# A change to a kernel

A Trainium2 kernel in Tile. Each change is traced through the code before it is run; then its result is given, and at the end why.

## The inputs

From the reference program:

~~~python
D_MODEL = 2048
BATCH = 1
SEQ = 256
DEPTH = 1
GDN_HEADS = 8
GDN_HEAD_DIM = 128
GDN_WIDTH = GDN_HEADS * GDN_HEAD_DIM
CONV_WIDTH = 4
GDN_CHUNK = 64
MOBA_HEADS = 8
MOBA_HEAD_DIM = 128
MOBA_WIDTH = MOBA_HEADS * MOBA_HEAD_DIM
MOBA_BLOCK = 256
MOBA_TOPK = 3
MOBA_QCHUNK = 128
NORM_EPS = 1e-6
NEG_INF = -1e30
SPLITS = (3 * GDN_WIDTH, GDN_WIDTH, GDN_HEADS, GDN_HEADS, 3 * MOBA_WIDTH, MOBA_WIDTH, D_MODEL, D_MODEL)
IN_WIDTH = 3 * GDN_WIDTH + GDN_WIDTH + 2 * GDN_HEADS + 3 * MOBA_WIDTH + MOBA_WIDTH + 2 * D_MODEL
kernel_name = "hybrid_gdn_moba_gated_merge"
_drawn_inputs = setup_inputs
def setup_inputs(seed: int = 0) -> dict:
    key = jax.random.key(seed)
    ks = jax.random.split(key, 12)
    f32 = jnp.float32
    x = jax.random.normal(ks[0], (BATCH, SEQ, D_MODEL), f32)
    pre_norm_w = 1.0 + 0.05 * jax.random.normal(ks[1], (DEPTH, D_MODEL), f32)
    w_in = jax.random.normal(ks[2], (DEPTH, D_MODEL, IN_WIDTH), f32) * (D_MODEL ** -0.5)
    conv_w = jax.random.normal(ks[3], (DEPTH, CONV_WIDTH, 3 * GDN_WIDTH), f32) * (CONV_WIDTH ** -0.5)
    a_log = jnp.log(jax.random.uniform(ks[4], (DEPTH, GDN_HEADS), f32, minval=1.0, maxval=16.0))
    dt = jnp.exp(jax.random.uniform(ks[5], (DEPTH, GDN_HEADS), f32, minval=np.log(1e-3), maxval=np.log(1e-1)))
    dt_bias = dt + jnp.log(-jnp.expm1(-dt))
    gdn_norm_w = 1.0 + 0.05 * jax.random.normal(ks[6], (DEPTH, GDN_HEAD_DIM), f32)
    w_branch_a = jax.random.normal(ks[7], (DEPTH, GDN_WIDTH, D_MODEL), f32) * (GDN_WIDTH ** -0.5)
    w_branch_b = jax.random.normal(ks[8], (DEPTH, MOBA_WIDTH, D_MODEL), f32) * (MOBA_WIDTH ** -0.5)
    w_out = jax.random.normal(ks[9], (DEPTH, D_MODEL, D_MODEL), f32) * (D_MODEL ** -0.5)
    post_norm_w = 1.0 + 0.05 * jax.random.normal(ks[10], (DEPTH, D_MODEL), f32)
    return {"x": x, "pre_norm_w": pre_norm_w, "w_in": w_in, "conv_w": conv_w, "a_log": a_log,
            "dt_bias": dt_bias, "gdn_norm_w": gdn_norm_w, "w_branch_a": w_branch_a,
            "w_branch_b": w_branch_b, "w_out": w_out, "post_norm_w": post_norm_w}
def setup_inputs(seed=0):
    import zlib
    import numpy as np
    out = dict(_drawn_inputs(seed))
    spreads = {}
    factors = {}
    for name, (base, spread) in spreads.items():
        noise = np.random.default_rng([zlib.crc32(name.encode()), seed]).standard_normal(out[name].shape)
        drawn = base * np.exp(spread * noise) if base else spread * noise
        out[name] = __import__('jax').numpy.asarray(drawn.astype(out[name].dtype))
    for name, factor in factors.items():
        out[name] = (out[name] * factor).astype(out[name].dtype)
    return out
~~~

## The kernel

This version passes the check below. Parts that the changes do not touch are left out, as marked.

~~~python
from contextlib import ExitStack
import concourse.bass as bass
import concourse.tile as tile
from concourse import mybir
from concourse.masks import make_identity
from concourse._compat import with_exitstack
F32 = mybir.dt.float32
F32R = mybir.dt.float32r
BF16 = mybir.dt.bfloat16
AF = mybir.ActivationFunctionType
ALU = mybir.AluOpType
AX = mybir.AxisListType
P = 128
EPS = 1e-6
NEG = -1e30
WARM = 2
WARM2 = 1
STATS = 1, 2, 4, 5
PG_WAIT = 3.5
PGT_WAIT = 1
D_WAIT = 6.5
SC_WAIT = 4
T_WAIT = (5, 4, 4, 4)
M_WAIT = 2
W_WAIT = 5
L_WAIT = 6
LC_WAIT = 5.5
INV = (0.56, 2)
SLOW = 8
V_WAIT1 = 3
V_WAIT2 = 6
SV_WAIT = 1
OS_WAIT = 3
A_WAIT1 = 1.5
A_WAIT2 = 1.5
A_WAIT3 = 5
A_WAIT4 = 1
G_WAIT = (4, 5)
ORDER = (
    "q0 mv0 zg0 q1 kq2 kq3 zg1 v0 v1 v2 ga0 zm0 zm1 mv1 v3 mk0 mk1 mk2 mk3 ga1 ga2 ua0 ua1"
).split()
class Halves:
    def __init__(self, *halves):
        self.halves = halves
    def __getitem__(self, i):
        p, k, *rest = i
        n = self.halves[0].shape[1]
        first = k.start if isinstance(k, slice) else k
        o = first // n * n
        k = slice(k.start - o, k.stop - o) if isinstance(k, slice) else k - o
        return self.halves[first // n][(p, k, *rest)]
class Queue:
    def __init__(self):
        self.items = []
        self.wait = 0.0
    def add(self, gen):
        self.items.append(gen)
    def tick(self):
        self.wait -= 0.5
        while self.items and self.wait <= 1e-6:
            try:
                self.wait += next(self.items[0])
            except StopIteration:
                self.items.pop(0)
        if not self.items:
            self.wait = 0.0
    def drain(self):
        while self.items:
            self.tick()
@with_exitstack
# ... lines 71 to 85 left out
):
    nc = tc.nc
    B, S, D = x.shape
    NT = S // P
    KT = D // P
    H = a_log.shape[1]
    HD = gdn_norm_w.shape[1]
    GW = H * HD
    NTAP = conv_w.shape[1]
    assert B == 1 and NT == 2 and HD == P and H == 8
    xf = x.rearrange("b s d -> (b s) d")
    of = out.rearrange("b s d -> (b s) d")
# ... lines 98 to 100 left out
    wo = w_out.rearrange("o d f -> (o d) f")
    CQ, CK, CV, CZ = 0, GW, 2 * GW, 3 * GW
    CMQ = 4 * GW + 2 * H
    CMK, CMV, CMZ = CMQ + GW, CMQ + 2 * GW, CMQ + 3 * GW
    CGA = CMQ + 4 * GW
    CGB = CGA + D
    cst = ctx.enter_context(tc.tile_pool(name="cst", bufs=1))
    big = ctx.enter_context(tc.tile_pool(name="big", bufs=1))
    wraw = ctx.enter_context(tc.tile_pool(name="wraw", bufs=3))
    wspl = ctx.enter_context(tc.tile_pool(name="wspl", bufs=3))
    wk = ctx.enter_context(tc.tile_pool(name="wk", bufs=2))
    dram = ctx.enter_context(tc.tile_pool(name="dram", bufs=1, space=bass.MemoryType.DRAM))
    early = ExitStack()
    wf = early.enter_context(tc.tile_pool(name="wf", bufs=8))
    acc = ctx.enter_context(tc.tile_pool(name="acc", bufs=4, space=bass.MemoryType.PSUM))
    aux = ctx.enter_context(tc.tile_pool(name="aux", bufs=4, space=bass.MemoryType.PSUM))
    def acc_tile(name):
        return acc.tile([P, 512], F32, tag="acc", name=name)
    def aux_tile(name):
        return aux.tile([P, 512], F32, tag="aux", name=name)
    gq, vq, mq = Queue(), Queue(), Queue()
    aq, bq = Queue(), Queue()
    after = [0]
    extra = []
    held = []
    def tick():
        after[0] -= 0.5
        for q in (gq, vq, mq, *(() if held else (aq, bq)), *extra):
            q.tick()
    pin = tc.keep_in_program_order
    def mm(*args, **kwargs):
        return pin(nc.tensor.matmul(*args, **kwargs))
    def tr(*args):
        return pin(nc.tensor.transpose(*args))
    NCV = 3 * GW // P
    nba = 2 * H
    ZG = (0, 348, 696, GW + nba)
    ZW, ZBA = ZG[3] - ZG[2], GW - ZG[2]
    nrow = cst.tile([KT, P], F32, name="nrow")
    rawk = [big.tile([P, KT // 2, 512], F32, tag=f"g{i}", name=f"rawf_k{i}") for i in range(2)]
    ones = cst.tile([P, P], F32, name="ones")
    nc.vector.memset(ones, 1.0)
    warm = aux_tile("warm")
    for i in range(WARM):
        mm(warm[:, :P], ones, ones, start=True, stop=True)
    pfirst = [acc_tile(f"a_k0_{m}") for m in range(4)]
    zeros = rawk[1][:, KT // 2 - 1]
    nc.vector.memset(zeros, 0.0)
    mm(pfirst[0], ones, zeros, start=True, stop=False)
    nc.scalar.dma_start(rawk[0][:, 0, :P], w_in[:P, CK : CK + P])
    nc.scalar.dma_start(nrow, pre_norm_w.rearrange("o (k p) -> (o k) p", p=P))
    prow = big.tile([P, P], F32, tag="ga", name="prow")
    xall = big.tile([P, NT, D], F32, tag="u1", name="x")
    xs = [xall[:, t, :] for t in range(NT)]
    for c in range(KT // 2):
        for t in range(NT):
            cs = slice(c * 256, (c + 1) * 256)
            nc.sync.dma_start(xs[t][:, cs], xf[t * P : (t + 1) * P, cs])
        for k in range(2 * c, 2 * c + 2):
            c0 = 0 if k else P
            nc.sync.dma_start(rawk[k // 8][:, k % 8, c0:], w_in[k * P : (k + 1) * P, CK + c0 : CK + 512])
    ident = cst.tile([P, P], F32, name="ident")
    make_identity(nc, ident)
    rstd = cst.tile([P, NT], F32, name="rstd")
    epst = cst.tile([P, 1], F32, name="epst")
    nc.vector.memset(epst, EPS)
    pin(nc.scalar.copy(rstd, epst.to_broadcast([P, NT])))
    nc.vector.memset(prow, 0.0)
    nc.sync.dma_start(prow[0 : NTAP * NCV, :], conv_w.rearrange("o t (m p) -> (o t m) p", p=P))
    nc.sync.dma_start(prow[NTAP * NCV : NTAP * NCV + 1, :], gdn_norm_w)
    adrow = cst.tile([1, nba], F32, name="adrow")
    nc.sync.dma_start(adrow[:, :H], a_log)
    nc.sync.dma_start(adrow[:, H:], dt_bias)
    mask_t = cst.tile([P, P], F32, name="mask_t")
# ... lines 175 to 178 left out
    tri_u = cst.tile([P, P], F32, name="tri_u")
# ... lines 180 to 183 left out
    mask_m = cst.tile([P, 2 * P], F32, name="mask_m")
# ... lines 185 to 194 left out
    xps = [cst.tile([P, NTAP - 1 + S], F32, name=f"xp_{i}") for i in range(3)]
# ... lines 196 to 199 left out
    def split(raw, shape, name):
        splits[0] += 1
        pool = fourth[0] if fourth and splits[0] % 4 == 0 else wspl
        hi = pool.tile(shape, F32R, tag="hi", name=f"hi_{name}")
        lo = pool.tile(shape, F32R, tag="lo", name=f"lo_{name}")
        nc.scalar.copy(hi, raw)
        nc.vector.tensor_tensor(lo, raw, hi.bitcast(F32), op=ALU.subtract)
        return hi, lo
    ncol = cst.tile([P, KT], F32, name="ncol")
    hT = Halves(*(big.tile([P, KT // 2, 2 * S], F32R, tag=f"hT{i}", name=f"hT_{i}") for i in range(2)))
    ssx = cst.tile([P, NT, 4], F32, name="ssx")
    def turn(c):
        pts = [aux_tile(f"hTp_{c}_{i}") for i in range(1 if c else 2)]
        pts = [pts[0][:, :S], pts[-1][:, S:]]
        for k in range(2):
            for t in range(NT):
                f = (2 * c + k) * P
                tr(pts[k][:, t * P : (t + 1) * P], xs[t][:, f : f + P], ident)
        return pts
    def turned(c, pt):
        hi = wspl.tile([P, 2, 512], F32R, tag="hi", name=f"hi_k0_{c}")
        lo = wspl.tile([P, 2, 512], F32R, tag="lo", name=f"lo_k0_{c}")
        for i in range(2):
            k = 2 * c + i
            pr, raw = pt[i], rawk[k // 8][:, k % 8]
            begin = 0 if k else P
            if k == 0:
                pin(nc.scalar.copy(hi[:, i, :P], raw[:, :P]))
                pin(nc.vector.tensor_tensor(lo[:, i, :P], raw[:, :P], hi[:, i, :P].bitcast(F32), op=ALU.subtract))
            pin(nc.scalar.activation(hT[:, k, :S], pr, AF.Copy, scale=ncol[:, k : k + 1]))
            pin(nc.scalar.copy(hi[:, i, begin:], raw[:, begin:]))
            pin(
                nc.vector.scalar_tensor_tensor(
                    hT[:, k, S:], pr, ncol[:, k : k + 1], hT[:, k, :S].bitcast(F32), op0=ALU.mult, op1=ALU.subtract
                )
            )
            pin(
                nc.vector.tensor_tensor(
                    lo[:, i, begin:], raw[:, begin:], hi[:, i, begin:].bitcast(F32), op=ALU.subtract
                )
            )
            parts.append((hi[:, i], lo[:, i]))
    def stats(c):
        cs = slice(c * 512, (c + 1) * 512)
        for t in range(NT):
            j0 = wk.tile([P, 512], BF16, tag="jy", name=f"jx_{c}_{t}")
            if t == 0:
                pin(nc.scalar.activation(j0, xs[t][:, cs], AF.Square, accum_out=ssx[:, t, c : c + 1]))
            else:
                pin(
                    nc.vector.scalar_tensor_tensor(
                        j0, xs[t][:, cs], 1.0, xs[t][:, cs], op0=ALU.mult, op1=ALU.mult, accum_out=ssx[:, t, c : c + 1]
                    )
                )
    nrstd = cst.tile([P, NT], F32, name="nrstd")
    qscale = cst.tile([P, NT], F32, name="qscale")
    dgs = [wf.tile([P, P], F32, tag="f256", name=f"dg_{t}") for t in range(NT)]
    def root():
        pin(nc.scalar.activation(rstd, rstd, AF.Sqrt, bias=epst, scale=1.0 / D))
    def factors():
        pin(nc.vector.reciprocal(rstd, rstd))
        pin(nc.vector.tensor_scalar_mul(nrstd, rstd, -1.0))
        pin(nc.vector.tensor_scalar_mul(qscale, rstd, float(HD) ** -0.5))
        for t in range(NT):
            pin(nc.vector.tensor_scalar_mul(dgs[t], ident, rstd[:, t : t + 1]))
    parts = []
    def first_products(k, part):
        for m in range(4):
            ms, pt = slice(m * P, (m + 1) * P), pfirst[m]
            if (k, m) == (0, 0):
                if part == 0:
# ... lines 271 to 274 left out
            elif part == 0:
                mm(pt, parts[k][0][:, ms], hT[:, k, :], start=(k == 0), stop=False)
            else:
                mm(pt[:, :S], parts[k][1][:, ms], hT[:, k, :S], start=False, stop=(k == KT - 1))
    pnc = aux_tile("pnc")
    tr(pnc[:, :KT], nrow, ident[:KT, :KT])
    pin(nc.vector.tensor_copy(ncol, pnc[:, :KT]))
    pt = turn(0)
    for i in range(WARM2):
        mm(warm[:, :P], ones, ones, start=True, stop=True)
    turned(0, pt)
    for c in range(KT // 2):
        for i, part in ((0, 0), (0, 1), (1, 0), (1, 1)):
            if (i, part) == ((1, 0), (0, 1), (0, 0), (0, 1))[min(c, 3)] and 2 * c + 2 < KT:
                if c < 3 or c % 2:
                    pts = [turn(c + 1 + j) for j in range(1 if c < 3 else 2)]
                if c == STATS[-1] + 1:
                    factors()
                turned(c + 1, pts.pop(0))
                if c == STATS[-1]:
                    root()
            if (i, part) == (0, c < 2) and c in STATS:
                stats(STATS.index(c))
                if c == STATS[-1]:
                    pin(nc.vector.tensor_reduce(rstd, ssx, axis=AX.X, op=ALU.add))
            first_products(2 * c + i, part)
    rrow = cst.tile([P, S], F32, name="rrow")
    prr = aux_tile("prr")
    for t in range(NT):
        mm(prr[:, t * P : (t + 1) * P], ones, dgs[t], start=True, stop=True)
    nc.vector.tensor_copy(rrow, prr[:, :S])
    pcol = cst.tile([P, P], F32, name="pcol")
    pcp = aux_tile("pcp")
    tr(pcp[:, :P], prow, ident)
    mm(pcp[:, P : P + nba], ones[0:1, :], adrow, start=True, stop=True)
    nc.vector.tensor_copy(pcol, pcp[:, :P])
    nad = cst.tile([P, nba], F32, name="nad")
    nc.vector.tensor_copy(nad, pcp[:, P : P + nba])
    na, dtb = nad[:, :H], nad[:, H:]
    def proj_t(col, name):
        pts = [acc_tile(f"a_{name}_{m}") for m in range(2)]
        for kb in range(2):
            raw = wraw.tile([P, 8, 256], F32, tag="raw", name=f"raw_{name}_{kb}")
# ... lines 318 to 333 left out
    def proj_n(w, col, stat, nk, name, width=512, bank=acc_tile):
        pts = [bank(f"a_{name}_{t}")[:, :width] for t in range(NT)]
        for kb in range(nk // 4):
            raw = wraw.tile([P, 4, width], F32, tag="raw", name=f"raw_{name}_{kb}")
            nc.sync.dma_start(raw, w[kb * 512 : (kb + 1) * 512, col : col + width].rearrange("(k p) c -> p k c", p=P))
            for u in range(2):
                hi, lo = split(raw[:, 2 * u : 2 * u + 2, :], [P, 2, width], f"{name}_{kb}_{u}")
                for kk in range(2):
                    k = kb * 4 + u * 2 + kk
                    for t in range(NT):
                        sh = stat[:, k, t * P : (t + 1) * P]
                        sl = stat[:, k, S + t * P : S + (t + 1) * P]
                        mm(pts[t], sh, hi[:, kk, :], start=(k == 0), stop=False)
                        mm(pts[t], sh, lo[:, kk, :], start=False, stop=False)
                        mm(pts[t], sl, hi[:, kk, :], start=False, stop=(k == nk - 1))
                    tick()
        return pts
    beta = cst.tile([P, NT, H], F32, name="beta")
    gcol = cst.tile([P, NT, H], F32, name="gcol")
    gx = cst.tile([P, H], F32, name="gx")
    dec = big.tile([P, H, 3 * P], F32, tag="u1", name="dec")
# ... lines 355 to 357 left out
    def decays():
        pbt = [pt[:, ZBA:ZW] for pt in pzg]
        zz = cst.tile([P, NT, H], F32, name="zz")
        sp = cst.tile([P, NT, H], F32, name="sp")
# ... lines 362 to 368 left out
        pin(nc.scalar.activation(sp, sp, AF.Exp, scale=-1.0))
        pin(nc.scalar.activation(na, na, AF.Exp))
        pin(nc.scalar.activation(sp, sp, AF.Ln, bias=ones[:, 0:1]))
        pin(nc.vector.scalar_tensor_tensor(sp, zz, 0.0, sp, op0=ALU.max, op1=ALU.add))
# ... lines 373 to 391 left out
        grs = cst.tile([nba, P], F32, name="grs")
        nc.vector.tensor_copy(grs, pgt[0:nba, :P])
        g_d = dram.tile([nba, P], F32, name="g_d")
        nc.gpsimd.dma_start(g_d, grs)
        grow = big.tile([P, NT, H, P], F32, tag="z0", name="grow")
# ... lines 397 to 421 left out
        one = wk.tile([P, 2], F32, tag="mx", name="one")
        pin(nc.vector.memset(one, 1.0))
        identity.append(big.tile([P, 16, 64], F32, tag="tv", name="tv"))
# ... lines 425 to 440 left out
    def halves(pt, name):
        y = wf.tile([P, S], F32, tag="f256", name=f"y_{name}")
        nc.scalar.copy(y, pt[:, S:])
        nc.vector.tensor_tensor(y, pt[:, :S], y, op=ALU.add)
        return y
    def conv_silu(y, m, late=None):
        xp = xps[xpi[0] % 3]
        xpi[0] += 1
# ... lines 449 to 458 left out
    HG = H // 2
    gsl, gvt = [], []
    for g in range(2):
        gt = big.tile([P, HG * 6 * P + NT * HG * P], F32, tag=f"g{g}", name=f"gdn_{g}")
        gsl.append(gt[:, : HG * 6 * P].rearrange("p (h n) -> p h n", h=HG))
        gvt.append(gt[:, HG * 6 * P :].rearrange("p (t h e) -> p t h e", t=NT, h=HG))
    def sl(h):
        return gsl[h // HG][:, h % HG, :]
    def vt(t, h):
        return gvt[h // HG][:, t, h % HG, :]
    nrm = cst.tile([P, 2, NT, H], F32, name="nrm")
    ssk, ssq = nrm[:, 0], nrm[:, 1]
    cj = cst.tile([P, NT, H], F32, name="cj")
    sk = cst.tile([P, NT, H], F32, name="sk")
    ssoo = cst.tile([P, NT, H], F32, name="ssoo")
    fo = cst.tile([P, NT, H], F32, name="fo")
    l_d = dram.tile([4, H, 64, 64], F32, name="l_d")
    t_d = dram.tile([4, H, 64, 64], F32, name="t_d")
    sc_left = [H]
    def score_pair(h, kT, qT):
        kqs = []
        for m in range(2):
            kq = big.tile([P, 2, 2 * S], F32R, tag=("tt", "tw")[m], name=f"kq_{h + m}")
# ... lines 482 to 491 left out
        for m in range(2):
            for t in range(NT):
                i = 2 * m + t
                jq = wk.tile([P, P], BF16, tag="jq", name=f"jq_{h + m}_{t}")
# ... lines 496 to 506 left out
    def scores(h, kq):
        p1 = aux_tile(f"s1_{h}")
        p2 = aux_tile(f"s2_{h}")
        for t, pt in enumerate((p1.rearrange("p (a n) -> p a n", a=2), p2[:, :S].rearrange("p (a n) -> p a n", a=2))):
# ... lines 511 to 513 left out
        jk = wk.tile([P, P], BF16, tag="jk", name=f"jk_{h}")
# ... lines 515 to 544 left out
    def lazily(make):
        made = []
        def get():
            if not made:
                made.append(make())
            return made[0]
        return get
    def zm_tile():
        assert not decaying
        return big.tile([P, H // 2, NT, 2 * P], F32, tag="z0", name="zm")
    z_tiles = {
        "zg": lazily(lambda: big.tile([P, NT, GW], F32, tag="z2", name="zg")),
# ... lines 557 to 559 left out
    def gate_columns(n, t, c0, c1):
        if n == "zm":
            return zm()[:, c0 // S : c1 // S, t, :]
        return zg()[:, t, c0:c1]
    def silu_out(n, c0, c1, pts):
        for t in range(NT):
            pin(
                nc.scalar.activation(
                    gate_columns(n, t, c0, c1), pts[t][:, : c1 - c0], AF.Silu, scale=rstd[:, t : t + 1]
                )
            )
    def silu_gate(n, c):
        c0, c1 = (ZG[c], ZG[c + 1]) if n == "zg" else (c * 512, (c + 1) * 512)
        silu_out(n, c0, c1, proj_n(w_in, {"zg": CZ, "zm": CMZ}[n] + c0, hT, KT, f"{n}{c}", c1 - c0))
    kTs = [[] for _ in range(H // 2)]
    def keys(p):
        pk = proj_t(CK + 2 * p * P, f"k{2 * p}")
        kTs[p] += [halves(pk[m], f"k{2 * p + m}") for m in range(2)]
        for m in range(2):
            conv_silu(kTs[p][m], H + 2 * p + m)
    def queries(p):
        h = 2 * p
        pq = proj_t(CQ + h * P, f"q{h}")
        qTs = [halves(pq[m], f"q{h + m}") for m in range(2)]
        for m in range(2):
            conv_silu(qTs[m], h + m)
        gq.add(score_pair(h, kTs[p], qTs))
        if p == H // 2 - 1:
            gq.add(inverse())
            gq.add(solve())
    inv = []
    def inverse():
        lc = big.tile([P, 64, 64], F32, tag="u1", name="lc")
        (tv,) = identity
        tw = big.tile([P, 16, 64], F32, tag="tw", name="tw")
        rows = [slice(16 * r, 16 * r + 16) for r in range(4)]
        yield 0.5
        for js in rows:
            nc.gpsimd.dma_start(lc[0:32, js], l_d.rearrange("b h j i -> (b h) j i")[:, js])
        def copy(r, g):
            pin(nc.scalar.copy(lc[32 * g : 32 * g + 32, rows[r]], lc[0:32, rows[r]]))
        yield LC_WAIT
# ... lines 602 to 625 left out
        for t, tag in enumerate(("tt", "tw")):
            tl = big.tile([P, H, P], F32, tag=tag, name=f"inv_{t}")
# ... lines 628 to 634 left out
        tmp = big.tile([P, NT, H, 64], F32, tag="tv", name="tmp")
        def blocks(name):
            pts = [aux_tile(f"{name}_{t}") for t in range(NT)]
            return [pt.rearrange("p (h c) -> p h c", h=H) for pt in pts]
# ... lines 639 to 656 left out
    def moved(blocks, back, name, writer=nc.gpsimd):
        n = blocks.shape[1] // 4
        d = dram.tile([4, P, n], F32, name=f"{name}_d")
        pin(writer.dma_start(d.rearrange("i (r j) x -> (i r) (j x)", j=4), blocks))
        pin(nc.gpsimd.dma_start(back.rearrange("p (i x) -> p i x", i=4), d.rearrange("i k x -> k i x")))
    def v_tok(h, vTs):
        yield V_WAIT1
        tl = big.tile([P, 2, 4 * P], F32, tag="tt", name=f"vx_{h}")
        blocks = tl[:, 0].rearrange("p (j m t c) -> p m t j c", j=4, m=2, t=NT)
# ... lines 666 to 671 left out
        back = tl[:, 1].rearrange("p (i m t c) -> p t m i c", i=4, m=2, t=NT)
# ... lines 673 to 682 left out
    def values(p):
        h = 2 * p
        pv_ = proj_t(CV + h * P, f"v{h}")
        vTs = [halves(pv_[m], f"v{h + m}") for m in range(2)]
        for m in range(2):
            conv_silu(vTs[m], 2 * H + h + m)
        vq.add(v_tok(h, vTs))
        v_left[0] -= 1
        after[0] = SLOW
    ga_ = big.tile([P, D // 512, NT, 512], F32, tag="ga", name="ga")
    spare = ga_[:, D // 512 - 1].rearrange("p t n -> p (t n)")
    def ga(c, t):
        return ga_[:, c, t, :]
    def free_tile(shape, dtype, tag, name):
        gq.drain()
        return big.tile(shape, dtype, tag=tag, name=name)
    gb_tile = lazily(lambda: free_tile([P, D // 512, NT, 512], F32, "g1", "gb"))
    obs = []
    def ob_tile():
        while not obs:
            gq.tick()
        return obs[0]
    def gate_place(n, c, t):
        return ga(c, t) if n == "ga" else gb_tile()[:, c, t, :]
    def sigmoid_gate(n, col, c):
        pts = proj_n(w_in, col + c * 512, hT, KT, f"{n}{c}")
        for t in range(NT):
            nc.scalar.activation(gate_place(n, c, t), pts[t], AF.Sigmoid, scale=rstd[:, t : t + 1])
# ... lines 711 to 715 left out
    def block(w, c, h, x):
        return w[h * 512 : (h + 1) * 512, (c + x) * 512 : (c + x + 1) * 512].rearrange("(k p) c -> p k c", p=P)
    def fetch(tq, w, c, order):
        for i in order:
            nc.gpsimd.dma_start(tq[i], block(w, c, *((0, 0), (1, 1), (0, 1))[i]))
    def weight_sums(tq, w, c, wait):
        yield wait
        for o, a in ((0, 2), (1, 0)):
            for u in range(2):
                us = slice(2 * u, 2 * u + 2)
                pin(nc.vector.tensor_tensor(tq[o][:, us], tq[o][:, us], tq[a][:, us], op=ALU.add))
                yield 1
            if o == 0:
                nc.gpsimd.dma_start(tq[2], block(w, c, 1, 1), accum_op=ALU.add)
        formed.append(True)
    def prepare(tq, w, c, order):
        fetch(tq, w, c, order)
        formed.clear()
        sq.add(weight_sums(tq, w, c, T_WAIT[len(tqs)]))
        tqs.append(tq)
    def product(a, raw, banks, first, name):
        for u in range(2):
            hi, lo = split(raw[:, 2 * u : 2 * u + 2, :], [P, 2, 512], f"{name}_{u}")
            for kk in range(2):
                k = 2 * u + kk
                for (ah, al), pt, new in zip(a, banks, first):
                    mm(pt, ah[:, k], hi[:, kk, :], start=(new and k == 0), stop=False, skip_group_check=True)
                    mm(pt, ah[:, k], lo[:, kk, :], start=False, stop=False, skip_group_check=True)
                    mm(pt, al[:, k], hi[:, kk, :], start=False, stop=(k == 3), skip_group_check=True)
                tick()
    def quarters(x):
        def quarter(t, h):
            ks = slice(4 * h, 4 * h + 4)
            return x[:, ks, t * P : (t + 1) * P], x[:, ks, S + t * P : S + (t + 1) * P]
        return quarter
    def load(w, h, c, name):
        raw = wraw.tile([P, 4, 512], F32, tag="raw", name=f"raw_{name}{c}_{h}")
        nc.sync.dma_start(raw, w[h * 512 : (h + 1) * 512, c * 512 : (c + 1) * 512].rearrange("(k p) c -> p k c", p=P))
        return raw
    def seven(quarter, s_, tq, w, c, banks, name, fill=lambda i: None, done=lambda b: None):
        c11, c12, c21, c22 = banks
        s5 = tq[0][:, 0]
        product([quarter(0, 0)], load(w, 0, c, name), [c21], [True], f"{name}p1")
        fill(0)
        while not (formed and s_):
            for q in (dq, sq, iq, wq, mq):
                q.tick()
        product([s_[0]], tq[0], [c12], [True], f"{name}p5")
        nc.scalar.copy(c11, c21)
        product([s_[1]], tq[1], [c21], [False], f"{name}p6")
        dq.add(steps(lambda: nc.scalar.copy(s5, c12), lambda: nc.vector.tensor_tensor(c12, s5, c21, op=ALU.subtract)))
        nc.gpsimd.dma_start(tq[1], block(w, c, 1, 0), accum_op=ALU.add)
        fill(1)
        dq.drain()
        product([quarter(0, 1)], load(w, 1, c, name), [c11], [False], f"{name}p2")
        product([s_[2]], tq[2], [c21], [False], f"{name}p7")
        dq.add(steps(lambda: nc.vector.tensor_tensor(c22, s5, c21, op=ALU.subtract), lambda: done(c11)))
        fill(2)
        product([s_[3]], load(w, 1, c + 1, name), [c12], [False], f"{name}p3")
        dq.drain()
        dq.add(steps(lambda: done(c12), lambda: done(c22)))
# ... lines 777 to 779 left out
    dq = Queue()
    extra.append(dq)
    def steps(*fs):
        for f in fs:
            yield 0.5
            f()
    def later(f):
        yield 1
        f()
    def branch_pair(i):
        c = 2 * i
        while not oas:
            sq.tick()
            gq.tick()
        if i:
            bq.drain()
        if not fourth:
            aq.drain()
            early.close()
            fourth.append(ctx.enter_context(tc.tile_pool(name="wx", bufs=1)))
        c11, c12, c21, c22 = (acc_tile(f"a_ua{c}_{n}") for n in ("11", "12", "21", "22"))
        place = {id(c11): (c, 0), id(c12): (c + 1, 0), id(c21): (c, 1), id(c22): (c + 1, 1)}
        def done(b):
            cc, t = place[id(b)]
            nc.vector.tensor_tensor(ga(cc, t), ga(cc, t), b, op=ALU.mult)
        gate = gate_beside(*(("ga", 3, CGA), ("gb", 0, CGB))[i])
        def beside(j):
            if j == 3:
                if i == 0:
                    z = [z_tile(k, "ua2") for k in range(3)]
                    prepare(z, wa, 2, (0, 1, 2))
                else:
                    gb23 = gb_tile()[:, 2:4].rearrange("p c t n -> p (c t) n")
                    prepare((gb23, z_tile(0, "ub"), z_tile(2, "ub")), wb, 0, (0, 2, 1))
            gate(j)
# ... lines 815 to 817 left out
    def gate_beside(n, g, col):
        quarter = quarters(hT)
        pts = [aux_tile(f"a_{n}{g}_{t}") for t in range(NT)]
        def gate(h):
            raw = load(w_in[:, col : col + D], h, g, n)
            product([quarter(0, h), quarter(1, h)], raw, pts, [h == 0] * 2, f"{n}{g}_{h}")
            if h == 3:
                for t in range(NT):
                    nc.scalar.activation(gate_place(n, g, t), pts[t], AF.Sigmoid, scale=rstd[:, t : t + 1])
        return gate
    def z_tile(i, name):
        return big.tile([P, 4, 512], F32, tag=f"z{i}", name=f"tq_{name}_{i}")
    iq = Queue()
    extra.append(iq)
    ob_sums = []
    def sum_tiles(name):
        tls = [big.tile([P, 2, 4, P], F32R, tag=tg, name=f"{name}_{tg}") for tg in ("tt", "tw", "tv")]
        last = [wk.tile([P, 4, P], F32R, tag="s", name=f"{name}4_{p}") for p in ("hi", "lo")]
        return [tl[:, 0] for tl in tls] + last[:1], [tl[:, 1] for tl in tls] + last[1:]
    def input_sums():
        hi, lo = sum_tiles("obs")
        l = big.tile([P, 4, 4, P], F32, tag="z1", name="obs_f")
        l = [l[:, i] for i in range(4)]
        quarter = quarters(obs[0])
        def whole(o, t, h):
            a, b = (x.bitcast(F32) for x in quarter(t, h))
            nc.vector.tensor_tensor(l[o], a, b, op=ALU.add)
        def less(o, a, b):
            nc.vector.tensor_tensor(l[o], l[a], l[b], op=ALU.subtract)
        def part(i):
            nc.scalar.copy(hi[i], l[i])
            nc.vector.tensor_tensor(lo[i], l[i], hi[i].bitcast(F32), op=ALU.subtract)
        yield 2
        whole(2, 1, 0)
# ... lines 852 to 867 left out
        part(3)
        ob_sums.extend(zip(hi, lo))
    def solve():
        oT = big.tile([P, H, 2 * S], F32R, tag="u1", name="oaT")
        oaT[0] = oT
        def step(t, which):
            for g in range(2):
                ps = aux_tile(f"sv_{t}_{which}_{g}")
                p3 = ps.rearrange("p (h e) -> p h e", e=P)
                for hh in range(4):
                    h = g * 4 + hh
                    o_ = slice(hh * P, (hh + 1) * P)
                    w = inv[t][:, h, :] if which == 0 else sl(h)[:, P : 2 * P]
                    mm(ps[:, o_], w, vt(0 if which else t, h), start=True, stop=True)
                if which == 0:
                    nc.scalar.copy(gvt[g][:, t], p3)
                else:
                    nc.vector.tensor_tensor(gvt[g][:, 1], gvt[g][:, 1], p3, op=ALU.subtract)
        def normed(t, oz):
            pso = [aux_tile(f"so_{t}_{g}") for g in range(2)]
            for g, ps in enumerate(pso):
                for hh in range(4):
                    h = g * 4 + hh
                    o_ = slice(hh * P, (hh + 1) * P)
                    if t == 0:
                        mm(ps[:, o_], sl(h)[:, 2 * P : 3 * P], vt(0, h), start=True, stop=True)
                    else:
                        mm(ps[:, o_], sl(h)[:, 3 * P : 4 * P], vt(0, h), start=True, stop=False)
                        mm(ps[:, o_], sl(h)[:, 5 * P : 6 * P], vt(1, h), start=False, stop=True)
            for g, ps in enumerate(pso):
                for hh in range(4):
                    h = g * 4 + hh
                    jq = wk.tile([P, P], BF16, tag="jq", name=f"jo_{t}_{h}")
                    nc.scalar.activation(
                        jq, ps[:, hh * P : (hh + 1) * P], AF.Square, accum_out=ssoo[:, t, h : h + 1]
                    )
                yield 0.5
            nc.vector.tensor_scalar(
                fo[:, t, :], ssq[:, t, :], EPS, EPS * P, op0=ALU.add, op1=ALU.mult
            )
            nc.vector.scalar_tensor_tensor(
                fo[:, t, :], ssoo[:, t, :], 1.0 / P, fo[:, t, :], op0=ALU.mult, op1=ALU.add
            )
            nc.scalar.activation(fo[:, t, :], fo[:, t, :], AF.Sqrt)
            nc.vector.reciprocal(fo[:, t, :], fo[:, t, :])
            for g in range(2):
                for hh in range(4):
                    h = g * 4 + hh
                    nc.vector.scalar_tensor_tensor(
                        oz[:, g, hh, :],
                        pso[g][:, hh * P : (hh + 1) * P],
                        fo[:, t, h : h + 1],
                        zg()[:, t, h * P : (h + 1) * P],
                        op0=ALU.mult,
                        op1=ALU.mult,
                    )
                yield 0.5
        gn = pcol[:, NTAP * NCV : NTAP * NCV + 1]
        def halved(hi, lo, p3):
            nc.scalar.activation(hi, p3, AF.Copy, scale=gn)
            nc.vector.scalar_tensor_tensor(lo, p3, gn, hi.bitcast(F32), op0=ALU.mult, op1=ALU.subtract)
        def turned_outputs(ozs):
            a = {}
            for t in (1, 0):
                for g in range(2):
                    pt = aux_tile(f"ot_{t}_{g}")
                    for hh in range(4):
                        tr(pt[:, hh * P : (hh + 1) * P], ozs[t][:, g, hh, :], ident)
                    a[t, g] = pt.rearrange("p (h n) -> p h n", n=P)
            for t in (1, 0):
                for g in range(2):
                    ks = slice(4 * g, 4 * g + 4)
                    halved(oT[:, ks, t * P : (t + 1) * P], oT[:, ks, S + t * P : S + (t + 1) * P], a[t, g])
                yield 1
            oa_f = big.tile([P, 2, 4, P], F32, tag="tv", name="oa_f")
            x, y = (oa_f[:, i] for i in range(2))
            nc.scalar.copy(x, a[1, 1])
            nc.vector.tensor_tensor(a[1, 1], a[1, 0], x, op=ALU.subtract)
            nc.scalar.copy(y, a[0, 0])
            nc.vector.tensor_tensor(a[0, 0], a[1, 1], y, op=ALU.subtract)
            nc.scalar.copy(x, a[0, 0])
            yield 1
            nc.vector.tensor_tensor(a[0, 1], a[0, 1], x, op=ALU.add)
            nc.vector.tensor_tensor(a[1, 0], y, a[1, 0], op=ALU.subtract)
            yield 1
            sums = [None] * 4
            for i, o, tag in ((0, (1, 1), "tt"), (1, (0, 0), "tw"), (3, (0, 1), None), (2, (1, 0), "tv")):
                if tag:
                    tl = big.tile([P, 2, 4, P], F32R, tag=tag, name=f"oas_{i}")
                    sums[i] = tl[:, 0], tl[:, 1]
                else:
                    sums[i] = [wk.tile([P, 4, P], F32R, tag="s", name=f"oas_{i}_{n}") for n in ("hi", "lo")]
                halved(*sums[i], a[o])
                yield 1
            oas.extend(sums)
        while vq.items or v_left[0]:
            yield 1
        for t, which in ((0, 0), (0, 1), (1, 0)):
            step(t, which)
            yield SV_WAIT
        ozs = [big.tile([P, 2, HG, P], F32, tag=tg, name=f"oz_{t}") for t, tg in enumerate(("tv", "tw"))]
        for t in range(NT):
            yield from normed(t, ozs[t])
        obs.append(big.tile([P, H, 2 * S], F32R, tag="g0", name="obT"))
        tg = big.tile([P, 2, 4, 512], F32, tag="g1", name="tq_g")
        tz = big.tile([P, 4, 512], F32, tag="z2", name="tq_z")
        tq = tg[:, 0], tg[:, 1], tz
        prepare(tq, wa, 0, (0, 2, 1))
        yield OS_WAIT
        while attended[0] < H:
            yield 0.5
        held.append(True)
        yield from turned_outputs(ozs)
        held.pop()
    mv = big.tile([P, NT, GW], F32, tag="z1", name="mv")
    def attention_values(c):
        pts = proj_n(w_in, CMV + c * 512, hT, KT, f"mv{c}")
        for t in range(NT):
            nc.scalar.activation(mv[:, t, c * 512 : (c + 1) * 512], pts[t], AF.Copy, scale=rstd[:, t : t + 1])
    attended = [0]
    def attend(h, qTs, kTs):
        yield A_WAIT1
        ss, mxs, sms = [], [], []
        for m in range(2):
            qT, kT = qTs[m], kTs[m]
            ps = aux_tile(f"ms_{h + m}")
            mm(ps[:, 0:P], qT[:, :P], kT[:, :P], start=True, stop=True)
            mm(ps[:, P : 3 * P], qT[:, P:], kT, start=True, stop=True)
            s = wk.tile([P, 3 * P], F32, tag="s", name=f"s_{h + m}")
            mx = wk.tile([P, 2], F32, tag="mx", name=f"mx_{h + m}")
            sm = wk.tile([P, 2], F32, tag="sm", name=f"sm_{h + m}")
            nc.vector.scalar_tensor_tensor(
                s[:, 0:P], ps[:, 0:P], qscale[:, 0:1], mask_m[:, P:], op0=ALU.mult, op1=ALU.add
            )
            nc.vector.scalar_tensor_tensor(
                s[:, P:], ps[:, P : 3 * P], qscale[:, 1:2], mask_m, op0=ALU.mult, op1=ALU.add
            )
            nc.vector.tensor_reduce(mx[:, 0:1], s[:, 0:P], axis=AX.X, op=ALU.max, negate=True)
            nc.vector.tensor_reduce(mx[:, 1:2], s[:, P:], axis=AX.X, op=ALU.max, negate=True)
            nc.scalar.activation(s[:, 0:P], s[:, 0:P], AF.Exp, bias=mx[:, 0:1], accum_out=sm[:, 0:1])
            nc.scalar.activation(s[:, P:], s[:, P:], AF.Exp, bias=mx[:, 1:2], accum_out=sm[:, 1:2])
# ... lines 1009 to 1012 left out
        for s, sm in zip(ss, sms):
            nc.scalar.activation(s[:, 0:P], s[:, 0:P], AF.Copy, scale=sm[:, 0:1])
            nc.scalar.activation(s[:, P:], s[:, P:], AF.Copy, scale=sm[:, 1:2])
        yield 0.5
        blocks = spare[:, : 6 * P]
        to = blocks.rearrange("p (i m b r) -> p m b i r", i=4, m=2, b=3)
        for m in range(2):
            pin(nc.vector.transpose(to[:, m], ss[m].rearrange("p (b c i) -> p b i c", b=3, i=4)))
        back = wk.tile([P, 6 * P], F32, tag="pT", bufs=1, name=f"pT_{h}")
        moved(blocks, back, f"pT_{h}", nc.scalar)
        pT = back.rearrange("p (j m b r) -> p m b j r", j=4, m=2, b=3)
        attended[0] += 2
        yield A_WAIT3
        gate = zm()[:, h // 2].rearrange("p t x -> p (t x)").rearrange("p (j m t r) -> p m t j r", j=4, m=2, t=NT)
        for m in range(2):
            po = aux_tile(f"po_{h + m}")
            hc = slice((h + m) * P, (h + m + 1) * P)
            mm(po[:, :S], mv[:, 0, hc], pT[:, m, 0:2], start=True, stop=False)
            mm(po[:, P:S], mv[:, 1, hc], pT[:, m, 2], start=False, stop=True)
            nc.vector.tensor_tensor(
                gate[:, m], po[:, :S].rearrange("p (t j r) -> p t j r", t=NT, j=4), gate[:, m], op=ALU.mult
            )
        bq.add(split_attention(h, gate))
    def split_attention(h, om):
        yield A_WAIT4
        while not obs:
            yield 0.5
        obT = obs[0]
        for m in range(2):
            hi, lo = (obT[:, h + m, c0 : c0 + S].rearrange("p (t j r) -> p t j r", t=NT, j=4) for c0 in (0, S))
            nc.scalar.copy(hi, om[:, m])
            nc.vector.tensor_tensor(lo, om[:, m], hi.bitcast(F32), op=ALU.subtract)
        yield 0.5
    zq = Queue()
    extra.append(zq)
    def turned_gate(p):
        yield G_WAIT[p > 0]
        blocks = ga_[:, 2, p % 2]
        to = blocks.rearrange("p (i m t r) -> p t m i r", i=4, m=2, t=NT)
        x = zm()[:, p]
        for t in range(NT):
            pin(nc.vector.transpose(to[:, t], x[:, t].rearrange("p (m c i) -> p m i c", m=2, i=4)))
        moved(blocks, x.rearrange("p t x -> p (t x)"), f"zm_{p}")
    def attention(p):
        h = 2 * p
        pq = proj_t(CMQ + h * P, f"mq{h}")
        qTs = [halves(pq[m], f"mq{h + m}") for m in range(2)]
        pk = proj_t(CMK + h * P, f"mk{h}")
        kTs = [halves(pk[m], f"mk{h + m}") for m in range(2)]
        for m in range(2):
            nc.vector.tensor_tensor(kTs[m], kTs[m], rrow, op=ALU.mult)
        aq.add(attend(h, qTs, kTs))
    merged = []
    wq = Queue()
    extra.append(wq)
    def weighted(c, pb, wait=1):
        yield wait
        for t in range(NT):
            nc.vector.tensor_tensor(gb_tile()[:, c, t, :], gb_tile()[:, c, t, :], pb[t], op=ALU.mult)
            yield 0.5
        for t in range(NT):
            nc.vector.tensor_tensor(ga(c, t), ga(c, t), gb_tile()[:, c, t, :], op=ALU.add)
            yield 0.5
        merged.append(c)
    def branch(c):
        wq.add(weighted(c, proj_n(wb, c * 512, ob_tile(), H, f"ub{c}"), W_WAIT))
    for m in range(4):
        kTs[m // 2].append(halves(pfirst[m], f"k{m}"))
    pzg = proj_n(w_in, CZ + ZG[2], hT, KT, "zg2", ZW, aux_tile)
    late.append(lambda: silu_out("zg", ZG[2], GW, pzg))
    gq.add(decays())
    for m in range(4):
        conv_silu(kTs[m // 2][m % 2], H + m, late)
    for blk in ORDER:
# ... lines 1087 to 1100 left out
        elif n == "ua":
            branch_pair(c)
        else:
            sigmoid_gate(n, {"ga": CGA, "gb": CGB}[n], c)
    gq.drain()
    def ready(cond):
        while not cond():
            for q in (dq, sq, iq, wq, mq):
                q.tick()
    sigmoid_gate("gb", CGB, 1)
    bb = [acc_tile(f"a_ub0_{n}") for n in ("11", "12", "21", "22")]
    ready_halves = []
    def weighted_half(b):
        i = next(i for i in range(4) if bb[i] is b)
        c, t = i % 2, i // 2
        nc.vector.tensor_tensor(gb_tile()[:, c, t, :], gb_tile()[:, c, t, :], b, op=ALU.mult)
        nc.vector.tensor_tensor(ga(c, t), ga(c, t), gb_tile()[:, c, t, :], op=ALU.add)
        ready_halves.append(c)
        if ready_halves.count(c) == 2:
            merged.append(c)
# ... lines 1121 to 1123 left out
    mT = [big.tile([P, KT // 2, 2 * S], F32R, tag="u1", name="mT_0")]
    SH, SL = sum_tiles("sum")
    def freed(i):
        return gb_tile()[:, i // 2, i % 2, :]
    sf = [freed(i).rearrange("p (k n) -> p k n", n=P) for i in range(4)]
    y_sums, turned_blocks = [], []
    def merge(c):
        while c not in merged:
            yield 0.5
        yield M_WAIT
        p3s = []
        for t in range(NT):
            pt = aux_tile(f"mt_{c}_{t}")
            for q in range(4):
                tr(pt[:, q * P : (q + 1) * P], ga(c, t)[:, q * P : (q + 1) * P], ident)
            p3s.append(pt.rearrange("p (k n) -> p k n", n=P))
        for t, p3 in enumerate(p3s):
            ks = slice(4 * (c % 2), 4 * (c % 2) + 4)
            hi = mT[c // 2][:, ks, t * P : (t + 1) * P]
            lo = mT[c // 2][:, ks, S + t * P : S + (t + 1) * P]
            nc.scalar.copy(hi, p3)
            nc.vector.tensor_tensor(lo, p3, hi.bitcast(F32), op=ALU.subtract)
            if c == 0:
                nc.scalar.copy(sf[t], p3)
            yield 0.5
        turned_blocks.append(c)
        if c == 1:
            nc.vector.tensor_tensor(sf[2], sf[1], p3s[1], op=ALU.subtract)
            yield 0.5
            nc.vector.tensor_tensor(sf[3], sf[2], sf[0], op=ALU.subtract)
            yield 0.5
            nc.vector.tensor_tensor(sf[1], sf[0], sf[1], op=ALU.subtract)
            yield 0.5
            nc.vector.tensor_tensor(sf[0], p3s[0], sf[3], op=ALU.add)
            for i, j in enumerate((2, 3, 1, 0)):
                yield 1
                nc.scalar.copy(SH[i], sf[j])
                nc.vector.tensor_tensor(SL[i], sf[j], SH[i].bitcast(F32), op=ALU.subtract)
            y_sums.extend(zip(SH, SL))
    for c in range(2):
        mq.add(merge(c))
    branch(2)
    sigmoid_gate("gb", CGB, 3)
    root = wk.tile([P, 1], F32, tag="rstd", name="root")
    pin(nc.scalar.activation(root, epst, AF.Sqrt))
    while not merged[1:]:
        wq.tick()
    mT.append(big.tile([P, KT // 2, 2 * S], F32R, tag="hT0", name="mT_1"))
    mq.add(merge(2))
    first_half, second_half = quarters(mT[0]), quarters(mT[1])
    banks = [acc_tile(f"a_y0_{n}") for n in ("11", "12", "21", "22")]
    pb = [aux_tile(f"a_ub3_{t}") for t in range(NT)]
    def beside_first(i):
        if i < 2:
            product([ob(0, i), ob(1, i)], load(wb, i, 3, "ub"), pb, [i == 0] * 2, f"ub3_{i}")
        if i == 1:
            wq.add(weighted(3, pb))
            mq.add(merge(3))
            spare = big.tile([P, 2, 4, 512], F32, tag="hT1", name="tq_y2")
            ga01 = ga_[:, 0:2].rearrange("p c t n -> p (c t) n")
            tq_next.extend((spare[:, 0], ga01, spare[:, 1]))
            fetch(tq_next, wo, 2, (0, 2, 1))
    tq_next = []
    seven(first_half, y_sums, tqs[-1], wo, 0, banks, "y", fill=beside_first)
    postw = big.tile([P, D], F32, tag="z2", name="postw")
    nc.gpsimd.dma_start(postw, post_norm_w.broadcast_to([P, D]))
    yw = [big.tile([P, D], F32, tag=f"z{1 - t}", name=f"yw_{t}") for t in range(NT)]
    ssy_ = cst.tile([P, NT, 4], F32, name="ssy")
    ssy = [ssy_[:, t] for t in range(NT)]
    def weigh(c, t, pt, i=None, c0=0, width=512):
        jy = wk.tile([P, 512], BF16, tag="jy", name=f"jy_{c}_{t}_{c0}")[:, :width]
        cs = slice(c * 512 + c0, c * 512 + c0 + width)
        i = c if i is None else i
        pin(nc.scalar.activation(jy, pt, AF.Square, accum_out=ssy[t][:, i : i + 1]))
        pin(nc.vector.tensor_tensor(yw[t][:, cs], pt, postw[:, cs], op=ALU.mult))
    def so_far(t, first=None):
        rb = wk.tile([P, 2], F32, tag="mx", name=f"rb_{t}_{first is None}")[:, 0:1]
        if first is None:
            pin(nc.vector.tensor_reduce(rb, ssy[t][:, 0:3], axis=AX.X, op=ALU.add))
            pin(nc.vector.tensor_scalar(rb, rb, 1.0 / D, EPS, op0=ALU.mult, op1=ALU.add))
        else:
            pin(nc.vector.scalar_tensor_tensor(rb, ssy[t][:, 0:1], 1.0 / D, first, op0=ALU.mult, op1=ALU.add))
        return rb
    def finish(t, rb):
        rs = wk.tile([P, 1], F32, tag="rstd", name=f"rs_{t}")
        pin(nc.scalar.activation(rs, ssy[t][:, 3:4], AF.Sqrt, bias=rb, scale=1.0 / D))
        pin(nc.vector.reciprocal(rs, rs))
        begin = 0
        for i, (c0, c1) in enumerate(((0, 128), (128, 640), (640, 1216), (1216, 1792), (1792, D))):
            cs = slice(c0, c1)
            pin(
                nc.vector.scalar_tensor_tensor(
# ... lines 1216 to 1218 left out
            if t == 1 or i in (2, 4):
                cs = slice(begin, c1)
                begin = c1
                (nc.scalar if t == 1 and i % 2 else nc.sync).dma_start(of[t * P : (t + 1) * P, cs], yw[t][:, cs])
    def rest(c, h, pts):
        product([second_half(t, h) for t in range(NT)], load(wo, 2 + h, c, "y"), pts, [False, False], f"y{c}_{h}")
    parts = []
    def last_parts(kb):
        raw = load(wo, kb, 3, "y")
        tl = big.tile([P, 2, 2, 2, 512], F32R, tag=("g0", "hT1")[kb - 2], name=f"keep_{kb}")
        for u in range(2):
            hi, lo = tl[:, u, 0], tl[:, u, 1]
            pin(nc.scalar.copy(hi, raw[:, 2 * u : 2 * u + 2, :]))
            pin(nc.vector.tensor_tensor(lo, raw[:, 2 * u : 2 * u + 2, :], hi.bitcast(F32), op=ALU.subtract))
            parts.append((hi, lo))
# ... lines 1234 to 1238 left out
    def beside_second(i):
        if i == 0:
            rest(0, 1, (banks[0], banks[2]))
        elif i < 3:
            rest(1, i - 1, (banks[1], banks[3]))
        else:
            last_parts(2)
        if i == 1:
            for t in range(NT):
                weigh(0, t, banks[2 * t])
    rest(0, 0, (banks[0], banks[2]))
    seven(first_half, y_sums, tq_next, wo, 2, (c11, c12, c21, c22), "y", fill=beside_second)
    hx = big.tile([P, NT, D], F32, tag="u1", name="hx")
# ... lines 1252 to 1261 left out
    def last(t, pt, c0, width):
        for k in range(8):
            hi, lo = (x[:, k % 2, c0 : c0 + width] for x in parts[k // 2])
            sh, sl_ = (x[:, k % 4] for x in second_half(t, k // 4))
            mm(pt, sh, hi, start=False, stop=False, skip_group_check=True)
            mm(pt, sh, lo, start=False, stop=False, skip_group_check=True)
            mm(pt, sl_, hi, start=False, stop=(k == 7), skip_group_check=True)
# ... lines 1269 to 1279 left out
_INS = ["x", "pre_norm_w", "w_in", "conv_w", "a_log", "dt_bias", "gdn_norm_w", "w_branch_a", "w_branch_b", "w_out", "post_norm_w"]
_OUTS = [((1, 256, 2048), "float32")]
def kernel(**inputs):
# ... lines 1283 to 1289 left out
    for name in _INS:
        a = _np.ascontiguousarray(inputs[name])
        arrays[f"in_{name}_dram"] = a
        args.append(nc.dram_tensor(f"in_{name}_dram", a.shape, _mybir.dt.from_np(a.dtype), kind="ExternalInput").ap())
    for i, (shape, dtype) in enumerate(_OUTS):
        dt = _mybir.dt.from_np(_np.dtype(dtype))
        args.append(nc.dram_tensor(f"out_{i}_dram", shape, dt, kind="ExternalOutput").ap())
# ... lines 1297 to 1302 left out
~~~

## The check

Each version is built for the chip and then run in the instruction-level simulator with its race detector on. The run must end, and the outputs must be finite and agree with the reference within bounds. A version can fail by a data race, a semaphore race, a deadlock, NaN or inf, wrong values, a read of memory that it has not written, or a refusal by the build. The simulator fills memory that was never written with NaN and refuses most reads of bytes that still belong to an earlier tile. Tile gives a tile its slot at its first write; tiles of one tag take their slots in the order in which the code first writes them, while other ready work may be reordered; a deadlock over slots is found when the kernel is built.

## Change 1, to the kernel above

~~~diff
--- before.py
+++ after.py
@@ -35,7 +35,7 @@
 A_WAIT2 = 1.5
 A_WAIT3 = 5
 A_WAIT4 = 1
-G_WAIT = (4, 5)
+G_WAIT = (4, 5, 5, 7)
 ORDER = (
     "q0 mv0 zg0 q1 kq2 kq3 zg1 v0 v1 v2 ga0 zm0 zm1 mv1 v3 mk0 mk1 mk2 mk3 ga1 ga2 ua0 ua1"
 ).split()
@@ -924,31 +924,33 @@
                 yield 0.5
         gn = pcol[:, NTAP * NCV : NTAP * NCV + 1]
         def halved(hi, lo, p3):
+            hi, lo = (x.rearrange("p h (i y) -> p h i y", i=4) for x in (hi, lo))
             nc.scalar.activation(hi, p3, AF.Copy, scale=gn)
             nc.vector.scalar_tensor_tensor(lo, p3, gn, hi.bitcast(F32), op0=ALU.mult, op1=ALU.subtract)
-        def turned_outputs(ozs):
+        backs = [ga_[:, 1 + t].rearrange("p t n -> p (t n)") for t in range(NT)]
+        def turned(t, oz):
+            blocks = big.tile([P, H * P], F32, tag=("tt", "tv")[t], name=f"ot_{t}")
+            to = blocks.rearrange("p (j h y) -> p j h y", j=4, h=H)
+            for g in range(2):
+                hs = slice(g * HG, (g + 1) * HG)
+                pin(nc.vector.transpose(to[:, :, hs], oz[:, g].rearrange("p h (r j) -> p j h r", j=4)))
+            moved(blocks, backs[t], f"ot_{t}", nc.scalar)
+        def turned_outputs():
             a = {}
-            for t in (1, 0):
+            for t in range(NT):
+                whole_t = backs[t].rearrange("p (i h y) -> p h i y", i=4, h=H)
                 for g in range(2):
-                    pt = aux_tile(f"ot_{t}_{g}")
-                    for hh in range(4):
-                        tr(pt[:, hh * P : (hh + 1) * P], ozs[t][:, g, hh, :], ident)
-                    a[t, g] = pt.rearrange("p (h n) -> p h n", n=P)
-            for t in (1, 0):
+                    a[t, g] = whole_t[:, g * HG : (g + 1) * HG]
+            for t in range(NT):
                 for g in range(2):
                     ks = slice(4 * g, 4 * g + 4)
                     halved(oT[:, ks, t * P : (t + 1) * P], oT[:, ks, S + t * P : S + (t + 1) * P], a[t, g])
-                yield 1
-            oa_f = big.tile([P, 2, 4, P], F32, tag="tv", name="oa_f")
-            x, y = (oa_f[:, i] for i in range(2))
-            nc.scalar.copy(x, a[1, 1])
-            nc.vector.tensor_tensor(a[1, 1], a[1, 0], x, op=ALU.subtract)
-            nc.scalar.copy(y, a[0, 0])
-            nc.vector.tensor_tensor(a[0, 0], a[1, 1], y, op=ALU.subtract)
-            nc.scalar.copy(x, a[0, 0])
+                    yield 0.5
+            nc.vector.tensor_tensor(a[1, 1], a[1, 0], a[1, 1], op=ALU.subtract)
+            nc.vector.tensor_tensor(a[1, 0], a[0, 0], a[1, 0], op=ALU.subtract)
             yield 1
-            nc.vector.tensor_tensor(a[0, 1], a[0, 1], x, op=ALU.add)
-            nc.vector.tensor_tensor(a[1, 0], y, a[1, 0], op=ALU.subtract)
+            nc.vector.tensor_tensor(a[0, 0], a[1, 1], a[0, 0], op=ALU.subtract)
+            nc.vector.tensor_tensor(a[0, 1], a[0, 1], a[0, 0], op=ALU.add)
             yield 1
             sums = [None] * 4
             for i, o, tag in ((0, (1, 1), "tt"), (1, (0, 0), "tw"), (3, (0, 1), None), (2, (1, 0), "tv")):
@@ -968,17 +970,14 @@
         ozs = [big.tile([P, 2, HG, P], F32, tag=tg, name=f"oz_{t}") for t, tg in enumerate(("tv", "tw"))]
         for t in range(NT):
             yield from normed(t, ozs[t])
+            turned(t, ozs[t])
         obs.append(big.tile([P, H, 2 * S], F32R, tag="g0", name="obT"))
         tg = big.tile([P, 2, 4, 512], F32, tag="g1", name="tq_g")
         tz = big.tile([P, 4, 512], F32, tag="z2", name="tq_z")
         tq = tg[:, 0], tg[:, 1], tz
         prepare(tq, wa, 0, (0, 2, 1))
         yield OS_WAIT
-        while attended[0] < H:
-            yield 0.5
-        held.append(True)
-        yield from turned_outputs(ozs)
-        held.pop()
+        yield from turned_outputs()
     mv = big.tile([P, NT, GW], F32, tag="z1", name="mv")
     def attention_values(c):
         pts = proj_n(w_in, CMV + c * 512, hT, KT, f"mv{c}")
@@ -1046,8 +1045,8 @@
     zq = Queue()
     extra.append(zq)
     def turned_gate(p):
-        yield G_WAIT[p > 0]
-        blocks = ga_[:, 2, p % 2]
+        yield G_WAIT[p]
+        blocks = ga_[:, 2, p % 2] if p < 3 else spare[:, : 4 * P]
         to = blocks.rearrange("p (i m t r) -> p t m i r", i=4, m=2, t=NT)
         x = zm()[:, p]
         for t in range(NT):
~~~

### Trace

**Step 1. Hunks.**
- `G_WAIT` grows to four entries.
- `halved` views hi and lo as `[P,h,4,32]`.
- `backs` are new views of `ga_[:,1]` and `ga_[:,2]`.
- `turned(t, oz)` adds big tiles `ot_0` (tag "tt") and `ot_1` (tag "tv"), DVE transposes, and two DMAs per t through DRAM.
- `turned_outputs` drops four aux PSUM banks and `oa_f`, and computes its sums in place in `backs`.
- `solve` calls `turned` after each `normed`, and drops the `attended` wait and the `held` flag.
- `turned_gate` uses `G_WAIT[p]`, and `spare[:, :4*P]` for p=3.

**Step 2. Is the transpose layout right?** `oz[:, g]` is `[128, 4, 128]`; `"p h (r j) -> p j h r"` gives `[128,4,4,32]`. `to[:, :, hs]` is also `[128,4,4,32]`. The Trainium skill's VectorE page says DVE transposes 32×32 blocks independently, so `blocks[32q+r, j, h, y] = oz[32q+y, h, 4r+j]`. In `moved`, n = 1024/4 = 256 and d is `[4,128,256]`. The write view `(i r) (j x)` puts that value at `d[q, 4r+j, 32h+y]`. The read gives `back[e, q, h, y] = oz[32q+y, h, e]`. First element: q=r=j=0, y=0 gives token 0, channel 0. Middle: q=2, r=5, j=3, y=7 gives token 71, channel 23. Last: q=3, r=31, j=3, y=31 gives token 127, channel 127. `whole_t` reorders to `p h i y`, so the token is 32i+y, matching `(i y)` in `halved`. The layout agrees.

**Step 3. Are the operands legal?** Each view has a partition dim and at most three free dims, as the printed `split_attention` and `attend` transposes have. All start at partition 0, so two-SBUF-input DVE operations share a quadrant. The DMA sides step partitions only in dim 0. No GpSimd compute or DMA touches PSUM. Bytes: `ot_t` is 1024×4 = 4 KiB, equal to `oz` (2·4·128·4) and to `inv_0`, so no tag grows.

**Step 4. In-place algebra.** Old results: a11' = a10−a11; a00' = a11'−a00; a01' = a01+a00'; a10' = a00−a10. New order: a11 is formed from the old a10, then a10 from the old a00, then a00 from the new a11, then a01. The four results are the same. Both `halved` loops into `oT` precede them, so the original values reach `oT`. The order of t changes from (1,0) to (0,1), with no dependency between the two.

**Step 5. Slots "tt", "tv", "tw".** `ozs` hold "tv" and "tw". `ot_0` takes "tt" after `inv_0`, whose readers in the printed code are `step(0,0)`'s matmuls, coded before. `ot_1` takes "tv" after `oz_0`, whose last readers are the transposes of `turned(0)`. `oas_0` takes "tt" after `ot_0`'s DMA, `oas_1` takes "tw" after `oz_1`'s transposes, and `oas_2` takes "tv" after `ot_1`'s DMA. Every release depends on earlier code, so no cycle arises here.

**Step 6. DRAM and DMA ordering.** The write goes on the ACT queue and the read on GpSimd. Two queues give no completion order by themselves, but d and `ga_` are Tile tiles, whose accesses Tile tracks and guards with semaphores. The `pin`s add only program order. `turned(t)` follows `normed`'s last yield, so `oz` is written before its transpose.

**Step 7. Does removing `while attended[0] < H` expose tag "s"?** `wk` has `bufs=2`. `oas_3_hi` and `oas_3_lo` take both "s" slots and stay until `product([s_[3]], ...)` in `seven`. `attend` writes two "s" tiles per pair. If `attend(6)` were coded after `oas_3`, its `s` would wait for ua0's PE product, while its own `po` matmuls, pinned earlier on PE, wait for `s`: a deadlock. The removed wait excluded this. Now only queue timing does. `attend(6)` writes `s` about 3 units after mk3. `oas_3` is coded after v3, three solve steps at 1, about 4 units of `normed`, `OS_WAIT` 3, then 2+1+1+2: 16 units after solve begins its steps. That beginning depends on `inverse` and `v_tok`, and the tick rate on `proj_t`, all partly left out. The question stays open.

**Step 8. Who else writes `backs`?** `sigmoid_gate` for ga1 writes `ga(1,t)` after its 16 ticks, 8 units after mk3, and ga2 writes `ga(2,t)` 8 units later. Reads of `backs[0]` end at `oas_3`, reads of `backs[1]` at `oas_2`, the next sum. If ga1's sigmoid were traced first, the values would be wrong; Tile cannot repair program order. So `oas_3` must fall roughly between 3 and 8 units after mk3. `branch_pair` loops `while not oas` only after ga1 and ga2, so it does not enforce this.

**Step 9. `turned_gate` against `backs[1]`.** For p=0,1,2 blocks lie in `ga_[:,2]`, and for p=3 now in `spare`. Transposes and the outgoing DMA are traced in one tick, so `attend` cannot intervene between them; either order in `spare` is safe. Moving p=3 removes a write that would destroy `backs[1]` if it fell after the return DMA. Such a move is needed only when the transposed outputs are live around the last gate, which points to a late solve and so to the window of step 8. Where `turned_gate` is queued is left out (lines 1087 to 1100), so this is evidence and not proof. With p=3 at 7, `attend(6)`'s gate product must still come later: its waits 1.5, 0.5 and 5, plus `A_WAIT2` if it is spent in the omitted lines, total 7 to 8.5. Separate queues set the order.

**Step 10. PSUM and `held`.** `held` kept `aq` from taking aux banks while four `ot` tiles lived. Those banks are gone: `turned_outputs` now uses no PSUM, so dropping `held` releases nothing that needs protection. `normed` still takes two aux banks per t as before, and they end before `turned`.

**Step 11. Weighing.** Layout, algebra, operand rules and slots close. Two schedule risks remain: a deadlock over "s" if solve runs early, and wrong values if it runs late past ga1. No printed line shows either being met, and the p=3 relocation fits the safe window. The riskiest new access is the return DMA into `ga_[:,1]` and `ga_[:,2]` before ga1 and ga2; for it the closing fact is the `ORDER` entry placing `ga1 ga2` after `mk3`, with Tile ordering the traced accesses. The forecast is a pass with substantial doubt; a deadlock would be the likeliest failure.

Verdict before the run: it passes the check (chance of passing: 60 in 100).

### Result

The version was refused by the build.

~~~text
AssertionError: scalar_tensor_tensor: in0 lowers to [[4096, 128], [32, 4], [256, 4], [1, 32]], which has 3 free dimensions of more than one element; the compiler back end takes at most two besides the partition dimension (contiguous dimensions merge: slice or rearrange the operand so that they do, or issue one scalar_tensor_tensor per outer index) (the compiler back end: "ScalarTensorTensor instruction requires 2D or 3D inputs")
  line 62, in tick: self.wait += next(self.items[0])
  line 980, in solve: yield from turned_outputs()
  line 947, in turned_outputs: halved(oT[:, ks, t * P : (t + 1) * P], oT[:, ks, S + t * P : S + (t + 1) * P], a[t, g])
  line 929, in halved: nc.vector.scalar_tensor_tensor(lo, p3, gn, hi.bitcast(F32), op0=ALU.mult, op1=ALU.subtract)
~~~

## Trying a fix

All the message's numbers describe `in0`, the `p3` of `halved`. A partition row of `ga_` is 4·2·512 = 4096 elements. `whole_t` splits 1024 of them as `(i h y)`, with i stepping 8·32 = 256, h stepping 32 and y stepping 1, then orders them h, i, y. No two neighbours merge, since i does not step 32·4 inside h, so three free dimensions remain. `scalar_tensor_tensor` takes two; step 3 allowed three for every instruction. The change set it off by replacing the contiguous PSUM `p3` with `a[t, g]` cut from `whole_t`. Both calls of `halved` pass such a view. The in-place `tensor_tensor` lines match `split_attention`, which passes with three. A repair must drop one dimension per instruction; one loop in `halved` serves both calls and keeps the layout.

~~~diff
--- before.py
+++ after.py
@@ -927,5 +927,8 @@
             hi, lo = (x.rearrange("p h (i y) -> p h i y", i=4) for x in (hi, lo))
             nc.scalar.activation(hi, p3, AF.Copy, scale=gn)
-            nc.vector.scalar_tensor_tensor(lo, p3, gn, hi.bitcast(F32), op0=ALU.mult, op1=ALU.subtract)
+            for h in range(HG):
+                nc.vector.scalar_tensor_tensor(
+                    lo[:, h], p3[:, h], gn, hi[:, h].bitcast(F32), op0=ALU.mult, op1=ALU.subtract
+                )
         backs = [ga_[:, 1 + t].rearrange("p t n -> p (t n)") for t in range(NT)]
         def turned(t, oz):
~~~

Each `p3[:, h]` lowers to steps 256 and 1 with counts 4 and 32, two free dimensions, and `lo[:, h]` and `hi[:, h]` merge to 128 contiguous elements. The arithmetic and the bytes covered stay the same, with four instructions in place of one and no new tile. What remains is what the refusal hid: the order of `attend(6)` and `oas_3` over tag "s", and of the ga1 sigmoid against `backs`. The operand limit looks like the only certain fault. Chance of passing: 77 in 100.

The patched version deadlocked.

~~~text
DeadlockException: Deadlock detected!
Tile tq_y2_6171 (needed by I-6172, InstDMACopy from kernel.py::720) is waiting for a slot of tag 'hT1' of pool 'big' (bufs=1); all of that tag's slots are held by hT_1_167.
Tile tq_ua2_1_4897 (needed by I-4900, InstDMACopy from kernel.py::720) is waiting for a slot of tag 'z1' of pool 'big' (bufs=1); all of that tag's slots are held by mv_478.
Tile tq_ua2_0_4896 (needed by I-4899, InstDMACopy from kernel.py::720) is waiting for a slot of tag 'z0' of pool 'big' (bufs=1); all of that tag's slots are held by zm_2662.
Tile tq_ua2_2_4898 (needed by I-4901, InstDMACopy from kernel.py::720) is waiting for a slot of tag 'z2' of pool 'big' (bufs=1); all of that tag's slots are held by tq_z_4063.
Tile gb_5206 (needed by I-5209, InstDMACopy from kernel.py::720) is waiting for a slot of tag 'g1' of pool 'big' (bufs=1); all of that tag's slots are held by tq_g_4062.
[cut]
~~~

### A second try, on top of the first

The refusal is gone, so the first cause and patch held; a fault it hid now shows. The message is cut and names no tile of tag "s". Its lines are followers: `mv`, `zm` and `hT_1` are held by attention and PE work still to come, and `tq_g` and `tq_z` by `seven`. Step 7's deadlock is the likely head. Tag "s" has two slots, both taken by `oas_3`, and freed by `product([s_[3]], ...)`. If `attend(6)` is traced later, its scores wait for them, while its matmuls, pinned ahead of that product, wait for the scores through `pT`. The removed `attended` wait had excluded this. Putting it back before `turned_outputs` would push `oas_3` to about 6 units after `attended` is full, likely past ga1's write into `backs[0]`. It belongs directly before the "s" tiles.

~~~diff
--- before.py
+++ after.py
@@ -962,4 +962,6 @@
                     sums[i] = tl[:, 0], tl[:, 1]
                 else:
+                    while attended[0] < H:
+                        yield 0.5
                     sums[i] = [wk.tile([P, 4, P], F32R, tag="s", name=f"oas_{i}_{n}") for n in ("hi", "lo")]
                 halved(*sums[i], a[o])
~~~

`attended` reaches H only after the transposes that read the last scores are traced, so `oas_3` can no longer take "s" ahead of them. It fills some 5 units after mk3, before ga1's sigmoid at about 8, and `oas_2` follows one unit later, before ga2. No tile or PSUM bank is added. Two doubts weigh: the cut message may hide another head of the cycle, and the timing of the omitted yields could still let a gate overwrite `backs`. Chance of passing: 71 in 100.

The patched version passed the check.

The run confirms both patches together (the patched version was not run on a chip); that tag "s" headed the deadlock rests partly on left-out lines. The last patch cures it and delays `oas_3` and `oas_2` until attention is traced; making `oas_3` last would spare `oas_2`. In the first try, h and i would merge if h stepped 4·256 = 1024, not by "32·4", and "must drop one dimension" overlooks `tensor_tensor`.

## Why change 1 failed

`scalar_tensor_tensor` takes at most two free dimensions of more than one element after contiguous ones merge. The rule comes from the build's message. Before the change `p3` was contiguous PSUM.

The second fault is, by inference, a wait in a circle over tag "s". A tile written later in the code must not need a slot whose release comes after PE work that is pinned behind matmuls waiting for that same tile. The removed wait on `attended` kept this order: `attended[0] += 2` follows the last reads of a pair's scores.

On a chip. The build refuses this version, so no program exists and nothing reaches a chip.

The trace in hindsight. Step 3 went wrong. It said each view has "at most three free dims, as the printed `split_attention` and `attend` transposes have". It assumed one limit for every instruction. `split_attention` passes such views to `nc.scalar.copy` and `tensor_tensor`, and `attend` to `transpose`; neither is evidence for `scalar_tensor_tensor`. Step 2 had already found that `whole_t` reorders to `p h i y`; the strides of that order were the thing to write down beside the instruction's own limit.

Step 11 repeated the error when it counted the operand rules among what closes. It also claimed that the `ORDER` entry closes the writes into `ga_[:,1]` and `ga_[:,2]`. That entry orders projections and does not place `solve`, so step 8's question was left open.

Step 7 found the risk over "s" and rightly named what the removed wait excluded, but step 11 let it stand as a doubt under a pass. With the first fault gone the build reported a deadlock, and the patched version, which puts the wait before the "s" tiles, passed. Step 9 took the move of the last gate as a sign of a late `solve`. If tag "s" headed the deadlock, `oas_3` was traced before the scores of an `attend` still to come, which is early, so that sign misled. An order that only queue timing keeps deserved more weight than the layout that closed.

To carry over. When a change gives `scalar_tensor_tensor` a rearranged view, write out the steps and counts, merge what is contiguous, and check that at most two free dimensions remain. A view that `tensor_tensor`, `transpose` or a ScalarE copy accepts does not settle it. When a change drops a wait in the code that traces the program, find which shared slots it kept in order, and keep that order, for example with the wait directly before those tiles.
